# A change to a kernel

A Trainium2 kernel in Tile for eight cores. Each change is traced through the code before it is run; then its result is given, and at the end why.

## The inputs

From the reference program:

~~~python
D_MODEL = 1024
BATCH = 1
SEQ = 1024
DEPTH = 1
DEC_BATCH = 1
DEC_SEQ = 512
PAST_LEN = 128
MIX_WIDTH = D_MODEL
MLA_HEADS = 8
QK_NOPE = 64
QK_ROPE = 32
V_HEAD = 64
MLA_WIDTH = MLA_HEADS * V_HEAD
Q_LORA = 256
KV_LORA = 256
FNET_GROUPS = 4
FNET_WIDTH = MIX_WIDTH - MLA_WIDTH
FNET_GROUP_DIM = FNET_WIDTH // FNET_GROUPS
IN_COLS = Q_LORA + KV_LORA + QK_ROPE + FNET_WIDTH
D_FF = 2816
CONV_W = 3
ROPE_THETA = 10000.0
RMS_EPS = 1e-6
Q_BLOCK = 128
ATTN_SCALE = 1.0 / math.sqrt(QK_NOPE + QK_ROPE)
kernel_name = "hybrid_mla_fnet_convffn_encoder"
_drawn_inputs = setup_float32
def setup_float32(seed: int = 0) -> dict:
    key = jax.random.key(0)
    ks = jax.random.split(key, 20)
    f32 = jnp.float32
    def nrm(k, shape, fan_in):
        return jax.random.normal(k, shape, f32) * (fan_in ** -0.5)
    def gain(k, dim):
        return 1.0 + 0.02 * jax.random.normal(k, (DEPTH, dim), f32)
    return {
        "x_prompt": jax.random.normal(ks[0], (BATCH, SEQ, D_MODEL), f32),
        "x_sample": jax.random.normal(ks[1], (DEC_BATCH, DEC_SEQ, D_MODEL), f32),
        "g_pre_mix": gain(ks[2], D_MODEL),
        "w_in": nrm(ks[3], (DEPTH, D_MODEL, IN_COLS), D_MODEL),
        "g_q": gain(ks[4], Q_LORA),
        "w_uq": nrm(ks[5], (DEPTH, Q_LORA, MLA_HEADS * (QK_NOPE + QK_ROPE)), Q_LORA),
        "g_kv": gain(ks[6], KV_LORA),
        "w_ukv": nrm(ks[7], (DEPTH, KV_LORA, MLA_HEADS * (QK_NOPE + V_HEAD)), KV_LORA),
        "w_fnet": nrm(ks[8], (DEPTH, FNET_GROUPS, FNET_GROUP_DIM, FNET_GROUP_DIM), FNET_GROUP_DIM),
        "w_out": nrm(ks[9], (DEPTH, MIX_WIDTH, D_MODEL), MIX_WIDTH),
        "g_post_mix": gain(ks[10], D_MODEL),
        "g_pre_ffn": gain(ks[11], D_MODEL),
        "w_gate": nrm(ks[12], (DEPTH, D_MODEL, D_FF), D_MODEL),
        "w_up": nrm(ks[13], (DEPTH, D_MODEL, D_FF), D_MODEL),
        "conv_w": nrm(ks[14], (DEPTH, CONV_W, D_FF), CONV_W),
        "conv_b": 0.01 * jax.random.normal(ks[15], (DEPTH, D_FF), f32),
        "w_down": nrm(ks[16], (DEPTH, D_FF, D_MODEL), D_FF),
        "g_post_ffn": gain(ks[17], D_MODEL),
    }
def setup_float32(seed=0):
    import zlib
    import numpy as np
    out = dict(_drawn_inputs(seed))
    spreads = {}
    factors = {'g_pre_mix': 3.33,
     'g_q': 8.0,
     'g_kv': 8.0,
     'g_post_mix': 3.536,
     'g_pre_ffn': 3.388,
     'conv_b': 22.834,
     'g_post_ffn': 17.762}
    for name, (base, spread) in spreads.items():
        noise = np.random.default_rng([zlib.crc32(name.encode()), seed]).standard_normal(out[name].shape)
        drawn = base * np.exp(spread * noise) if base else spread * noise
        out[name] = __import__('jax').numpy.asarray(drawn.astype(out[name].dtype))
    for name, factor in factors.items():
        out[name] = (out[name] * factor).astype(out[name].dtype)
    return out
def setup_inputs():
    return {k: jnp.asarray(v).astype(jnp.bfloat16) for k, v in setup_float32(0).items()}
~~~

## The kernel

This version passes the check below. Parts that the changes do not touch are left out, as marked.

~~~python
import math
import ml_dtypes
import numpy as np
import concourse.bass as bass
from concourse import mybir
from concourse.libnrt import PhysicalAddress, get_dma_mask_from_physical, logical_to_physical_core_id
BF = mybir.dt.bfloat16
FH = mybir.dt.float16
F32 = mybir.dt.float32
ALU = mybir.AluOpType
AF = mybir.ActivationFunctionType
AX = mybir.AxisListType
ALL = ("core_a", "core_b", "hbm")
GROUPS = [list(range(8))]
EPS = 1e-6
NF = 22
MSCALE = 256.0
def input_shard_spec():
    return {
        "x_prompt": (None, ALL, None),
        "x_sample": (None, ALL, None),
        "w_uq": (None, None, ALL),
        "w_ukv": (None, None, ALL),
    }
def _tables():
    l = np.arange(128)
    a = 2 * np.pi * (np.outer(l, l) % 128) / 128
    sc = 1 / math.sqrt(128)
    ident = np.eye(128)
    cst = np.concatenate([ident, np.cos(a) * sc, -np.sin(a) * sc], 1).astype(np.float16)
    tp = np.zeros((8, 128, 8, 256), np.float16)
    ts = np.zeros((8, 128, 8, 128), np.float16)
    for r in range(8):
        k = np.arange(r * 128, r * 128 + 128)
        s = np.arange(1024).reshape(8, 128)
        a = 2 * np.pi * ((s[:, :, None] * k) % 1024) / 1024
        tp[r, :, :, :128] = (np.cos(a) / 32).transpose(1, 0, 2)
        tp[r, :, :, 128:] = (np.sin(a) / 32).transpose(1, 0, 2)
        k = np.arange(r * 64, r * 64 + 64)
        s = np.arange(512).reshape(8, 64)
        a = 2 * np.pi * ((s[:, :, None] * k) % 512) / 512
        for h in range(2):
            ts[r, h * 64 : h * 64 + 64, :, :64] = (np.cos(a) / math.sqrt(512)).transpose(1, 0, 2)
            ts[r, h * 64 : h * 64 + 64, :, 64:] = (np.sin(a) / math.sqrt(512)).transpose(1, 0, 2)
    tp = tp.reshape(8 * 128, 2048)
    ts = ts.reshape(8 * 128, 1024)
    pos = np.arange(1024, dtype=np.float32)
    inv = 10000.0 ** (-np.arange(0, 32, 2, dtype=np.float32) / 32)
    ang = (pos[:, None] * inv[None, :]).astype(np.float32).T
    c, s = np.cos(ang), np.sin(ang)
    rope = np.concatenate([c, c, -s, s], 0).astype(np.float16)
    rope_all = rope
    rope = np.concatenate([np.concatenate([rope[:, r * 128 : r * 128 + 128], rope[:, r * 64 : r * 64 + 64]], 1) for r in range(8)], 0)
    j = np.arange(128)
    pair = (j[:, None] % 64 == j[None, :] % 64).astype(np.float32)
    return cst, tp, ts, rope, pair, rope_all
def kernel(tc, ins, outs):
    nc = tc.nc
    cst, tp, ts, rope, pair, rope_all = _tables()
    d_cst = nc.inline_tensor(cst, "t_cst")
    d_tp = nc.inline_tensor(tp, "t_tp")
    d_ts = nc.inline_tensor(ts, "t_ts")
    d_rope = nc.inline_tensor(rope, "t_rope")
    d_rall = nc.inline_tensor(rope_all, "t_rall")
    d_pair = nc.inline_tensor(pair, "t_pair")
    pid = nc.partition_id()
    V, S, G, T, Y = nc.vector, nc.scalar, nc.gpsimd, nc.tensor, nc.sync
    x_p, x_s = ins["x_prompt"][0], ins["x_sample"][0]
    w_in, w_out = ins["w_in"][0], ins["w_out"][0]
    SYNC = mybir.DependencyInfo(mybir.DependencyClass.Sync, mybir.DependencyReason.DATA)
    def after(a, b):
        tc.add_manual_dep(a.ins, b.ins.name, SYNC, reason="gate")
    PEE, ACE, DVE, PLE = mybir.EngineType.PE, mybir.EngineType.Activation, mybir.EngineType.DVE, mybir.EngineType.Pool
# ... lines 74 to 76 left out
    ):
        def b1(name):
            return pp.tile([128, 512], F32, name=name, tag="b1", bufs=3)
        def b2(name):
            return pp.tile([128, 1024], F32, name=name, tag="b2", bufs=2)
        def bo(name):
            return pp.tile([128, 512], F32, name=name, tag="po", bufs=1)
        xr = keep.tile([128, 3, 512], BF, name="xr")
        gT = keep.tile([128, 108], F32, name="gT")
        gpm2 = keep.tile([128, 512], BF, name="gpm2")
        gpf2 = keep.tile([128, 512], BF, name="gpf2")
        cs = keep.tile([128, 384], FH, name="cs")
        pr = keep.tile([128, 128], F32, name="pr")
        eps = keep.tile([128, 1], F32, name="eps")
        ident = cs[:, 0:128]
        T9 = keep.tile([128, 9, 192], FH, name="T9")
        fT = keep.tile([128, 4, 192], FH, name="fT")
        x1 = keep.tile([128, 3, 512], F32, name="x1")
        h2 = keep.tile([128, 8, 196], FH, name="h2")
        hsend = keep.tile([128, 32], FH, name="hsend")
        hall = keep.tile([128, 10, 32], FH, name="hall")
        act = keep.tile([128, NF, 194], BF, name="act")
        wo = keep.tile([128, 8, 1024], BF, name="wo")
        wup = keep.tile([128, 8, 2816], BF, name="wup")
        scr = keep.tile([128, 1024], BF, name="scr")
        st = keep.tile([128, 32], F32, name="st")
        wz = keep.tile([128, 512], BF, name="wz")
        def rstd(dst, ssq, n, p=128):
            S.activation(dst, ssq, AF.Ln, scale=1.0 / n, bias=eps[0:p, :])
            S.activation(dst, dst, AF.Exp, scale=-0.5)
        def warm(n, bank=bo):
            d = bank("warm")
            for _ in range(n):
                T.matmul(d[:, 0:512], wz[:, 0:128], wz[:], start=True, stop=True)
        with tc.sbuf_pool(name="early", bufs=1) as ea:
            xp = ea.tile([128, 1024], BF, name="xp")
            xs = ea.tile([64, 1024], BF, name="xs")
            win = ea.tile([128, 8, 1056], BF, name="win")
            gr = ea.tile([108, 128], BF, name="gr")
            wkr = ea.tile([128, 8, 64], BF, name="wkr")
            hT = ea.tile([128, 8, 192], FH, name="hT")
            lat = ea.tile([128, 4, 192], FH, name="lat")
            lqa = ea.tile([128, 8, 384], FH, name="lqa")
            lkv = ea.tile([128, 8, 384], FH, name="lkv")
            krs = ea.tile([128, 192], FH, name="krs")
            kall = ea.tile([128, 8, 192], FH, name="kall")
            qall = ea.tile([128, 8, 128], FH, name="qall")
            rpg = ea.tile([128, 1024], FH, name="rpg")
            ub = ea.tile([128, 768], FH, name="ub")
            uall = ea.tile([128, 8, 768], FH, name="uall")
            tpt = ea.tile([128, 8, 256], FH, name="tpt")
            tst = ea.tile([128, 8, 128], FH, name="tst")
            rpo = ea.tile([128, 192], FH, name="rpo")
            wq = ea.tile([128, 2, 128], BF, name="wq")
            wkv = ea.tile([128, 2, 128], BF, name="wkv")
            wf = ea.tile([128, 4, 128], BF, name="wf")
            M12 = ea.tile([128, 2, 512], FH, name="M12")
            qs = ea.tile([128, 512], FH, name="qs")
            ks = ea.tile([128, 512], FH, name="ks")
            va = ea.tile([128, 12, 65], FH, name="va")
            ones = ea.tile([128, 128], BF, name="ones")
            asrc = ea.tile([64, 8, 192], FH, name="asrc")
            GH = [ea.tile([128, 512], FH, name=f"GH{i}") for i in range(3)]
            sq = scr[:, 0:768].rearrange("p (a t) -> p a t", a=4)
            rsb = ea.tile([128, 2, 192], F32, name="rsb")
            xnp = ea.tile([128, 1024], FH, name="xnp")
            xns = ea.tile([64, 1024], FH, name="xns")
            idb = ea.tile([128, 128], BF, name="idb")
            gatet = ea.tile([128, 8], FH, name="gatet")
            rtk = ea.tile([128, 2, 192], FH, name="rtk")
            mx = ea.tile([128, 12], F32, name="mx")
            mh = ea.tile([128, 4, 128], FH, name="mh")
            rc = ea.tile([128, 12], F32, name="rc")
            w3 = w_in.rearrange("(k p) n -> p k n", p=128)
            Y.dma_start(out=xp[:], in_=x_p)
            Y.dma_start(out=xs[:], in_=x_s)
            off = 0
            offs = {}
            Y.dma_start(out=cs[:], in_=d_cst[:, :])
            for n, cnt in (("g_pre_mix", 8), ("g_q", 2), ("g_kv", 2), ("g_pre_ffn", 8), ("conv_b", 22)):
                (Y if n == "g_pre_mix" else G).dma_start(out=gr[off : off + cnt, :], in_=ins[n][0].rearrange("(r c) -> r c", c=128))
                offs[n] = off
                off += cnt
            G.dma_start(out=gr[off : off + 66, :], in_=ins["conv_w"][0].rearrange("j (r c) -> (j r) c", c=128))
            offs["conv_w"] = off
            Y.dma_start(out=win[:, :, 256:544], in_=w3[:, :, 256:544])
            Y.dma_start(out=win[:, :, 0:256], in_=w3[:, :, 0:256])
            Y.dma_start(out=wkv[:], in_=ins["w_ukv"][0].rearrange("(c p) n -> p c n", p=128))
            Y.dma_start(out=wq[:, :, 0:96], in_=ins["w_uq"][0].rearrange("(c p) n -> p c n", p=128))
            Y.dma_start(out=rpo[64:128, :], in_=d_rope[bass.ds(pid * 64, 64), :])
            Y.dma_start(out=win[:, :, 544:1056], in_=w3[:, :, 544:1056])
            Y.dma_start(out=rpg[64:128, :], in_=d_rall[:, :])
            Y.dma_start(out=wf[:], in_=ins["w_fnet"][0].rearrange("g l d -> l g d"))
            with tc.manual_schedule(engines={PEE, ACE, DVE}):
                S.preload_act_table_set("natural_log_exp_and_others")
                V.memset(wz[:], 0.0)
                V.memset(eps[:], EPS)
                V.memset(ones[:], 1.0 / 256)
                G.memset(kall[96:128, :, :], MSCALE)
                G.memset(ks[96:128, :], MSCALE)
                G.memset(va[:, :, 64:65], 1.0)
                G.memset(mh[:], 0.0)
                G.memset(act[:, :, 128:130], 0.0)
                G.memset(hall[:], 0.0)
                warm(10)
                S.activation(scr[:], xp[:], AF.Square, accum_out=st[:, 0:1])
                rstd(st[:, 0:1], st[:, 0:1], 1024)
                V.scalar_tensor_tensor(xns[:], xs[:], 1.0, xs[:], ALU.mult, ALU.mult, accum_out=st[0:64, 1:2])
                rstd(st[0:64, 1:2], st[0:64, 1:2], 1024, 64)
                V.tensor_copy(idb[:], ident)
                gps = b1("gps")
                gpsb = gps[:].bitcast(BF)
                V.tensor_scalar(xnp[:], xp[:], st[:, 0:1], None, ALU.mult)
                V.tensor_scalar(xns[:], xs[:], st[0:64, 1:2], None, ALU.mult)
                T.transpose(gpsb[:, 0:8], gr[0:8, :], idb[0:8, 0:8])
                V.tensor_copy(gT[:, 0:8], gpsb[:, 0:8])
                for xn, P, c0 in ((xnp, 128, 0), (xns, 64, 128)):
                    tps = b1("tps")
                    tv = tps[:].bitcast(FH).rearrange("p (k t) -> p k t", k=8)[:, :, 0:P]
                    for k in range(8):
                        T.transpose(tv[:, k, :], xn[:, k * 128 : (k + 1) * 128], cs[0:P, 0:P])
                    if P == 128:
                        V.tensor_tensor(hT[:, :, 0:128], tv, gT[:, 0:8].unsqueeze(2).to_broadcast([128, 8, 128]), ALU.mult)
                    else:
                        for k in range(4):
                            S.activation(hT[:, k, 128:192], tv[:, k, :], AF.Copy, scale=gT[:, k : k + 1])
                        V.tensor_tensor(hT[:, 4:8, 128:192], tv[:, 4:8, :], gT[:, 4:8].unsqueeze(2).to_broadcast([128, 4, 64]), ALU.mult)
                warm(4)
                G.tensor_copy(wkr[:, :, 0:32], win[:, :, 512:544])
                G.tensor_copy(wkr[:, :, 32:48], win[:, :, 528:544])
                G.tensor_copy(wkr[:, :, 48:64], win[:, :, 512:528])
                G.tensor_copy(wq[:, :, 96:112], wq[:, :, 80:96])
                G.tensor_copy(wq[:, :, 112:128], wq[:, :, 64:80])
                lps = {}
                def lat_mm(w, i):
                    if i == 0:
                        lps[w] = b1("pl")
                    for k in range(8):
                        T.matmul(lps[w][:, i * 192 : i * 192 + 192], win[:, k, (2 * w + i) * 128 : (2 * w + i) * 128 + 128],
                                 hT[:, k, :], start=k == 0, stop=k == 7)
                    if i == 1:
                        S.activation(sq[:, 2 * w : 2 * w + 2, :], lps[w][:, 0:384].rearrange("p (i t) -> p i t", i=2), AF.Square)
                def lat_norm(w):
                    ms = bo("ms")
                    for i in range(2):
                        T.matmul(ms[:, 0:192], ones[:], sq[:, 2 * w + i, :], start=i == 0, stop=i == 1)
                    rstd(rsb[:, w, :], ms[:, 0:192], 1)
                    for i in range(2):
                        V.scalar_tensor_tensor(lat[:, 2 * w + i, :], lps[w][:, i * 192 : i * 192 + 192],
                                               gT[:, 8 + 2 * w + i : 9 + 2 * w + i], rsb[:, w, :], ALU.mult, ALU.mult)
                gps1 = b1("gps1")
                gps1b = gps1[:].bitcast(BF)
                T.transpose(gps1b[:, 0:12], gr[0:12, :], idb[0:12, 0:12])
                V.tensor_copy(gT[:, 8:12], gps1b[:, 8:12])
            pTs, atk = {}, {}
            lkvv = lkv[:].rearrange("p r (c t) -> p r c t", c=2)
            lqav = lqa[:].rearrange("p r (c t) -> p r c t", c=2)
            def krope():
                pk = b1("pkr")
                for k in range(8):
                    T.matmul(pk[64:128, 0:192], wkr[:, k, :], hT[:, k, :], start=k == 0, stop=k == 7)
                V.tensor_tensor(rtk[64:128, 0, :], pk[64:128, 0:192], rpo[64:128, :], ALU.mult)
                V.tensor_tensor(krs[64:96, :], rtk[64:96, 0, :], rtk[96:128, 0, :], ALU.add)
            pus_ = {}
            def u_mm(k0, k1):
                if k0 == 0:
                    pus_["p"] = b2("pu")
                for k in range(k0, k1):
                    T.matmul(pus_["p"][:, 0:512], hT[:, k, 0:128], win[:, k, 544:1056], start=k == 0, stop=k == 7)
                if k1 == 8:
                    S.activation(ub[:, 0:512], pus_["p"][:, 0:512], AF.Copy)
            def us_mm():
                pus = b2("pus")
                for k in range(8):
                    for h in range(2):
                        T.matmul(pus[h * 64 : h * 64 + 64, 0:256], hT[:, k, 128:192],
                                 win[:, k, 544 + h * 256 : 800 + h * 256], start=k == 0, stop=k == 7)
                S.activation(ub[:, 512:768], pus[:, 0:256], AF.Copy)
            def gains():
                gps2 = b1("gps2")
                gps2b = gps2[:].bitcast(BF)
                T.transpose(gps2b[:, 0:108], gr[:], idb[0:108, 0:108])
                V.tensor_copy(gT[:, 12:108], gps2b[:, 12:108])
            def k_mm():
                pk = [b1("pkk"), b1("pkk")]
                for c in range(2):
                    for h in range(2):
                        T.matmul(pk[h][h * 64 : h * 64 + 64, :].rearrange("p (r t) -> p r t", r=4), wkv[:, c, 0:64],
                                 lkvv[:, h * 4 : h * 4 + 4, c, 0:128], start=c == 0, stop=c == 1)
                S.activation(kall[0:64, 0:4, 0:128], pk[0][0:64, :].rearrange("p (r t) -> p r t", r=4), AF.Copy)
                V.tensor_copy(kall[0:64, 4:8, 0:128], pk[1][64:128, :].rearrange("p (r t) -> p r t", r=4))
            def ks_mm():
                pk = b1("pks")
                for c in range(2):
                    T.matmul(pk[0:64, :].rearrange("p (r t) -> p r t", r=8), wkv[:, c, 0:64], lkvv[:, :, c, 128:192], start=c == 0, stop=c == 1)
                S.activation(ks[0:64, :], pk[0:64, :], AF.Copy)
            def v_mm():
                pvv = b2("pv")
                for r in range(8):
                    for c in range(2):
                        T.matmul(pvv[:, r * 64 : r * 64 + 64], lkvv[:, r, c, 0:128], wkv[:, c, 64:128], start=c == 0, stop=c == 1)
                S.activation(va[:, 0:8, 0:64], pvv[:, 0:512].rearrange("p (r d) -> p r d", r=8), AF.Copy)
            def vs_mm():
                pvv = b2("pvs")
                for r in range(8):
                    h = r % 2
                    for c in range(2):
                        T.matmul(pvv[h * 64 : h * 64 + 64, r // 2 * 64 : r // 2 * 64 + 64], lkvv[:, r, c, 128:192], wkv[:, c, 64:128],
                                 start=c == 0, stop=c == 1)
                S.activation(va[:, 8:12, 0:64], pvv[:, 0:256].rearrange("p (r d) -> p r d", r=4), AF.Copy)
            def q_mm(i):
                pn, pq = b1("pqn"), (bo if i == 1 else b1)("pqr")
                t = 8 if i == 2 else 4
                dst = qs if i == 2 else qall[:, 4 * i : 4 * i + 4, :].rearrange("p r t -> p (r t)")
                pos = slice(512 * (i % 2), 512 * (i % 2) + 512)
                for c in range(2):
                    rhs = lqav[:, :, c, 128:192] if i == 2 else lqav[:, 4 * i : 4 * i + 4, c, 0:128]
                    T.matmul(pq[64:128, :].rearrange("p (r t) -> p r t", r=t), wq[:, c, 64:128], rhs, start=c == 0, stop=c == 1)
                    T.matmul(pn[0:64, :].rearrange("p (r t) -> p r t", r=t), wq[:, c, 0:64], rhs, start=c == 0, stop=c == 1)
                rtq = ea.tile([128, 512], FH, name="rtq", bufs=3)
                if i == 0:
                    V.tensor_tensor(rtq[64:128, :], pq[64:128, :], rpg[64:128, pos], ALU.mult)
                    S.activation(dst[0:64, :], pn[0:64, :], AF.Copy)
                else:
                    qraw = ea.tile([128, 512], F32, name="qraw", bufs=2)
                    S.activation(qraw[64:128, :], pq[64:128, :], AF.Copy)
                    G.tensor_tensor(rtq[64:128, :], qraw[64:128, :], rpg[64:128, pos], ALU.mult)
                    S.activation(dst[0:64, :], pn[0:64, :], AF.Copy)
                qadd[i] = (dst[64:96, :], rtq)
            qadd = {}
            def q_add(i):
                dst, rtq = qadd[i]
                V.tensor_tensor(dst, rtq[64:96, :], rtq[96:128, :], ALU.add)
            def pass1(j):
                s1 = b2("s1")
                for h in range(2):
                    T.matmul(s1[:, h * 512 : h * 512 + 512].rearrange("p (r t) -> p r t", r=4), qall[0:96, j, :],
                             kall[0:96, h * 4 : h * 4 + 4, 0:128], start=True, stop=True)
                V.reduce_max(mx[:, j : j + 1], s1[:], AX.X)
            def pass1s(i):
                s1 = b2("s1s")
                for h in range(2):
                    T.matmul(s1[:, h * 512 : h * 512 + 512], qs[0:96, (2 * i + h) * 128 : (2 * i + h) * 128 + 128], ks[0:96, :], start=True, stop=True)
                V.reduce_max(mx[:, 8 + 2 * i : 10 + 2 * i], s1[:].rearrange("p (h k) -> p h k", h=2), AX.X)
            def m12():
                for i in range(2):
                    pm = b1("pm12")
                    T.matmul(pm[:], cs[:, 128 + i * 128 : 256 + i * 128], wf[:].rearrange("l g d -> l (g d)"), start=True, stop=True)
                    S.activation(M12[:, i, :], pm[:], AF.Copy)
            qn = lambda ch: 2 if ch < 4 else 4
            def mhs(ch):
                j = ch * 2
                V.tensor_scalar(mh[:, ch % 2 * 2 : ch % 2 * 2 + qn(ch), 96:97], mx[:, j : j + qn(ch)].unsqueeze(2), -1.0 / MSCALE, None, ALU.mult)
            def maxrow(ch):
                pr96 = bo("pr96")
                for qt in range(qn(ch)):
                    T.matmul(pr96[:, qt * 128 : qt * 128 + 128], mh[:, ch % 2 * 2 + qt, :], ident, start=True, stop=True)
                if ch < 4:
                    S.activation(qall[96:97, 2 * ch : 2 * ch + 2, :], pr96[96:97, 0:256].rearrange("p (r t) -> p r t", r=2), AF.Copy)
                else:
                    S.activation(qs[96:97, :], pr96[96:97, :], AF.Copy)
            s2s = {}
            def pass2s_mm(i):
                s2s[i] = b2("s2s")
                for j in range(2):
                    kt = 2 * i + j
                    T.matmul(s2s[i][:, j * 512 : j * 512 + 512], ks[0:97, kt * 128 : kt * 128 + 128], qs[0:97, :], start=True, stop=True)
            def pass2s_exp(i):
                if i == 0:
                    pTs[4] = ea.tile([128, 4, 512], FH, name="pT", tag="pT", bufs=3)
                S.activation(pTs[4][:, 2 * i : 2 * i + 2, :].rearrange("p k q -> p (k q)"), s2s[i][:], AF.Exp, scale=1.0 / math.sqrt(96.0))
            def pass2(ch, i):
                if i == 0:
                    pTs[ch] = ea.tile([128, 8, 256], FH, name="pT", tag="pT", bufs=3)
                s2 = b1("s2")
                for j in range(2):
                    T.matmul(s2[:, j * 256 : j * 256 + 256].rearrange("p (r t) -> p r t", r=2), kall[0:97, 2 * i + j, 0:128],
                             qall[0:97, 2 * ch : 2 * ch + 2, :], start=True, stop=True)
                S.activation(pTs[ch][:, 2 * i : 2 * i + 2, :].rearrange("p k q -> p (k q)"), s2[:], AF.Exp, scale=1.0 / math.sqrt(96.0))
            def pv(ch):
# ... lines 357 to 366 left out
                atk[ch] = ea.tile([128, n, 64], FH, name="atk", tag=f"atk{n}", bufs=6 - n)
                V.tensor_tensor(atk[ch][:], pov[:, :, 0:64], rcv.to_broadcast([128, n, 64]), ALU.mult)
            def tr(c0, c1):
                pt = (b1 if c0 == 4 else bo)("pt")
                tiles = [(ch, qt) for ch in range(c0, c1) for qt in range(0, qn(ch), 2)]
# ... lines 372 to 387 left out
            def fa(part, g0, g1):
                if g0 == 0:
                    pgs[part] = b1("pg")
                for g in range(g0, g1):
                    for r in range(8):
                        T.matmul(pgs[part][:, g * 128 : g * 128 + 128].rearrange("p (a t) -> p a t", a=2), uall[:, r, g * 128 : g * 128 + 128],
                                 tpt[:, r, :].rearrange("p (a t) -> p a t", a=2)[:, :, part * 64 : part * 64 + 64], start=r == 0, stop=r == 7)
            def fa_out(part):
                S.activation(GH[part][:], pgs[part][:, 0:512], AF.Copy)
            def fas(g):
                if g == 0:
                    pgs["s"] = b2("pgs")
                pg = pgs["s"]
                for r in range(8):
                    for h in range(2):
                        T.matmul(pg[:, h * 512 + g * 128 : h * 512 + g * 128 + 128], uall[h * 64 : h * 64 + 64, r, 512 + g * 128 : 640 + g * 128],
                                 tst[h * 64 : h * 64 + 64, r, :], start=r == 0, stop=r == 7)
            def fas_out():
                S.activation(GH[2][:].rearrange("p (h n) -> p h n", h=2), pgs["s"][:].rearrange("p (h n) -> p h n", h=2)[:, :, 0:256], AF.Copy)
            def fb(part):
                pf = (bo if part == 2 else b1)("pf")
                for g in range(4):
                    for i in range(2):
                        T.matmul(pf[:, g * 64 : g * 64 + 64], M12[:, i, g * 128 : g * 128 + 128], GH[part][:, g * 128 + i * 64 : g * 128 + i * 64 + 64],
                                 start=i == 0, stop=i == 1)
                V.tensor_copy(fT[:, :, part * 64 : part * 64 + 64], pf[:, 0:256].rearrange("p (g t) -> p g t", g=4))
            def a2a(c, d):
                with tc.collective(replica_groups=GROUPS, shared_outs=[T9[0:64, 1:9, c:d], T9[64:128, 0:8, c:d]], sems=1) as cc:
                    (rv,) = cc.sems
                    i1 = cc.remote_dma_broadcast_einops(T9[0:64, 1:9, c:d], asrc[:, :, c:d], remote_sem=rv, rearrange="R p S f -> S p R f")
                    i2 = cc.remote_dma_broadcast_einops(T9[64:128, 0:8, c:d], asrc[:, :, c:d], remote_sem=rv, rearrange="R p S f -> S p R f")
                    cc.wait_inc(rv, i1 + i2, acquire=[T9[:, :, c:d]])
            lh = lambda k, a, b: T9[:, 2 * k + 1, a:b] if k < 4 else fT[:, k - 4, a:b]
            A0 = (0, 64, 130)
            H0 = (1, 65, 131)
            gpre = gT[:, 12:20]
            def sq_sum(src, c):
                S.activation(scr[:, 0:512], src, AF.Square, accum_out=st[:, c : c + 1])
            def pair_sum(c, p2):
                T.matmul(p2, pr[:], st[:, c : c + 1], start=True, stop=True)
            pms, sbs, hns, tms = {}, {}, {}, {}
            def mix(g, k0, k1):
                if k0 == 0:
                    pms[g] = b1("pm")
                for k in range(k0, k1):
                    for h in range(2):
                        T.matmul(pms[g][h * 64 : h * 64 + 64, :], lh(k, g * 64, g * 64 + 64), wo[:, k, h * 512 : h * 512 + 512],
                                 start=k == 0, stop=k == 7)
            def sA(g):
                sq_sum(pms[g][:], 2 + 4 * g)
            def pA(g):
                sbs["a", g] = bo("sba")[:, 0:1]
                pair_sum(2 + 4 * g, sbs["a", g])
            def rA(g):
                rstd(st[:, 3 + 4 * g : 4 + 4 * g], sbs["a", g], 1024)
            def tA(g):
                tms[g] = ea.tile([128, 512], F32, name="tmp", bufs=2)
                V.tensor_tensor(tms[g][:], pms[g][:], gpm2[:], ALU.mult)
            def resid(g):
                V.scalar_tensor_tensor(x1[:, g, :], tms[g][:], st[:, 3 + 4 * g : 4 + 4 * g], xr[:, g, :], ALU.mult, ALU.add)
            def sB(g):
                sq_sum(x1[:, g, :], 4 + 4 * g)
            def pB(g):
                sbs["b", g] = bo("sbb")[:, 0:1]
                pair_sum(4 + 4 * g, sbs["b", g])
            def rB(g):
                rstd(st[:, 5 + 4 * g : 6 + 4 * g], sbs["b", g], 1024)
            def hnorm(g):
                hns[g] = ea.tile([128, 512], FH, name="hn", bufs=2)
                V.tensor_scalar(hns[g][:], x1[:, g, :], st[:, 5 + 4 * g : 6 + 4 * g], None, ALU.mult)
            def trans(g):
                if g == 0:
                    sbs["t"] = b2("sbt")
                tv = sbs["t"][:].bitcast(FH)[:, g * 512 : g * 512 + 512].rearrange("p (j h t) -> p j h t", j=4, h=2)
                for j in range(4):
                    T.transpose(tv[:, j].rearrange("p h t -> p (h t)"), hns[g][:, j * 128 : j * 128 + 128], ident)
                V.tensor_tensor(h2[:, :, H0[g] : H0[g] + 64].rearrange("p (h j) t -> p j h t", h=2), tv,
                                gpre.rearrange("p (h j) -> p j h", h=2).unsqueeze(3).to_broadcast([128, 4, 2, 64]), ALU.mult)
            pue = {}
            def up(g, f0, f1):
                for f in range(f0, f1):
                    if f % 8 == 0:
                        pus2[g] = b1("pu2")
                    for k in range(8):
                        T.matmul(pus2[g][:, (f % 8) * 64 : (f % 8) * 64 + 64], wup[:, k, f * 128 : f * 128 + 128], h2[:, k, H0[g] : H0[g] + 64],
                                 start=k == 0, stop=k == 7)
                    pue[g, f // 8] = pus2[g]
            def upo(g, i):
                n = min(8, NF - 8 * i)
                S.activation(act[:, 8 * i : 8 * i + n, A0[g] : A0[g] + 64], pue[g, i][:, 0 : n * 64].rearrange("p (f t) -> p f t", t=64), AF.Copy)
            with tc.manual_schedule(engines={PEE, ACE, DVE, PLE}):
                with tc.collective(replica_groups=GROUPS, shared_outs=[lkv[:], kall[64:96, :, :], lqa[:], uall[:]], sems=4) as cc:
                    s_kv, s_kr, s_q, s_u = cc.sems
                    ag = "R p f -> S p R f"
                    lat_mm(1, 0)
                    lat_mm(1, 1)
                    lat_mm(0, 0)
                    lat_norm(1)
                    i_kv = cc.remote_dma_broadcast_einops(lkv[:], lat[:, 2:4, :].rearrange("p c t -> p (c t)"), remote_sem=s_kv, repeat=ag)
                    lat_mm(0, 1)
                    krope()
                    i_kr = cc.remote_dma_broadcast_einops(kall[64:96, :, :], krs[64:96, :], remote_sem=s_kr, repeat=ag)
                    lat_norm(0)
                    i_q = cc.remote_dma_broadcast_einops(lqa[:], lat[:, 0:2, :].rearrange("p c t -> p (c t)"), remote_sem=s_q, repeat=ag)
                    u_mm(0, 8)
                    us_mm()
                    i_u = cc.remote_dma_broadcast_einops(uall[:], ub[:], remote_sem=s_u, repeat=ag)
                    cc.wait_inc(s_kv, i_kv, acquire=[lkv[:]])
                    cc.wait_inc(s_kr, i_kr, acquire=[kall[64:96, :, :]])
                    G.tensor_copy(ks[64:96, :].rearrange("p (r t) -> p r t", r=8), kall[64:96, :, 128:192])
                    gains()
                    m12()
                    k_mm()
                    ks_mm()
                    v_mm()
                    vs_mm()
                    cc.wait_inc(s_q, i_q, acquire=[lqa[:]])
                    q_mm(0)
                    q_add(0)
                    q_mm(1)
                    q_mm(2)
                    warm(1, b2)
                    cc.wait_inc(s_u, i_u, acquire=[uall[:]])
                gate1 = G.tensor_copy(gatet[:, 0:1], uall[:, 7, 0:1])
                wup3 = ins["w_up"][0].rearrange("(k p) n -> p k n", p=128)
                after(Y.dma_start(out=tpt[:].rearrange("p r k -> p (r k)"), in_=d_tp[bass.ds(pid * 128, 128), :]), gate1)
                after(Y.dma_start(out=tst[:].rearrange("p r k -> p (r k)"), in_=d_ts[bass.ds(pid * 128, 128), :]), gate1)
                after(Y.dma_start(out=wo[:], in_=w_out.rearrange("(k p) n -> p k n", p=128)), gate1)
                gm = ins["g_post_mix"]
                gf = ins["g_post_ffn"]
                after(Y.dma_start(out=pr[:], in_=d_pair[:, :]), gate1)
                for h in range(2):
                    after(Y.dma_start(out=xr[h * 64 : h * 64 + 64, 0:2, :], in_=x_p[:, h * 512 : h * 512 + 512].rearrange("(g t) n -> t g n", t=64)), gate1)
                    after(Y.dma_start(out=xr[h * 64 : h * 64 + 64, 2, :], in_=x_s[:, h * 512 : h * 512 + 512]), gate1)
                    after(Y.dma_start(out=gpm2[h * 64 : h * 64 + 64, :], in_=gm[0:1, h * 512 : h * 512 + 512].to_broadcast([64, 512])), gate1)
                for c in range(2):
                    after(Y.dma_start(out=wup[:, :, c * 256 : c * 256 + 256], in_=wup3[:, :, c * 256 : c * 256 + 256]), gate1)
                pass1(0)
                pass1(1)
                mhs(0)
                q_add(1)
                warm(2)
                pass1(2)
                warm(2)
                maxrow(0)
                pass1(3)
# ... lines 534 to 574 left out
                def load_up(a, b, gate):
                    for c in range(a, b):
                        wups.append(Y.dma_start(out=wup[:, :, c * 256 : c * 256 + 256], in_=wup3[:, :, c * 256 : c * 256 + 256]))
                        after(wups[-1], wups[-4] if c > a + 2 else gate)
                load_up(2, 7, gate2)
                fa(0, 2, 3)
                maxrow(4)
                fa(0, 3, 4)
                fa_out(0)
                pass2s_mm(0)
                pass2s_exp(0)
                fa(1, 0, 1)
                fb(0)
# ... lines 588 to 606 left out
                for h in range(2):
                    after(Y.dma_start(out=gpf2[h * 64 : h * 64 + 64, :], in_=gf[0:1, h * 512 : h * 512 + 512].to_broadcast([64, 512])), wups[-2])
                fb(1)
                fas(0)
# ... lines 611 to 651 left out
        with tc.sbuf_pool(name="late", bufs=1, reuse_waits="tile") as la:
            wga = la.tile([128, 8, 2816], BF, name="wga")
            wga3 = ins["w_gate"][0].rearrange("(k p) n -> p k n", p=128)
            for c in range(11):
                wups.append(Y.dma_start(out=wga[:, :, c * 256 : c * 256 + 256], in_=wga3[:, :, c * 256 : c * 256 + 256]))
                after(wups[-1], wups[-4])
            wd = la.tile([128, NF, 1024], BF, name="wd")
# ... lines 659 to 677 left out
            def gate_a(f):
                pg2 = (bo if f % 4 == 3 else b1)("pg2")
                for k in range(8):
                    T.matmul(pg2[:, 0:196], wga[:, k, f * 128 : f * 128 + 128], h2[:, k, :], start=k == 0, stop=k == 7)
                cv = cvs[f] = la.tile([128, 194], F32, name="cv", bufs=3)
                S.activation(cv[:], pg2[:, 1:195], AF.Identity, scale=cw(1, f), bias=cb(f))
                V.scalar_tensor_tensor(cv[:], pg2[:, 0:194], cw(0, f), cv[:], ALU.mult, ALU.add)
                V.scalar_tensor_tensor(cv[:], pg2[:, 2:196], cw(2, f), cv[:], ALU.mult, ALU.add)
            def gate_b(f):
                ge = la.tile([128, 194], BF, name="ge", bufs=3)
                S.activation(ge[:], cvs[f][:], AF.Gelu_apprx_tanh)
                G.tensor_tensor(act[:, f, :], ge[:], act[:, f, :], ALU.mult)
            with tc.manual_schedule(engines={PEE, ACE, DVE}):
# ... lines 691 to 697 left out
                def down(g, f0, f1):
                    if f0 == 0:
                        pds[g] = b2("pd")
                    for f in range(f0, f1):
                        for h in range(2):
                            T.matmul(pds[g][h * 64 : h * 64 + 64, 0:512], act[:, f, A0[g] : A0[g] + 64], wd[:, f, h * 512 : h * 512 + 512],
                                     start=f == 0, stop=f == NF - 1)
                def finish(g):
                    pd = pds[g]
                    tmp = la.tile([128, 512], F32, name="tmp", bufs=2)
                    yb = la.tile([128, 2, 256], BF, name="yb", bufs=3)
# ... lines 709 to 743 left out
~~~

## The check

Each version is built for the chip and then run in the instruction-level simulator with its race detector on. The run must end, and the outputs must be finite and agree with the reference within bounds. A version can fail by a data race, a semaphore race, a deadlock, NaN or inf, wrong values, a read of memory that it has not written, or a refusal by the build. The simulator fills memory that was never written with NaN and refuses most reads of bytes that still belong to an earlier tile. Tile gives a tile its slot at its first write; tiles of one tag take their slots in the order in which the code first writes them, while other ready work may be reordered; a deadlock over slots is found when the kernel is built. The race detector takes semaphore waits and drains, with what follows from them, as order. Queue order serves between TensorE's matmuls and transposes, except in the row-tile case below; on another engine it does not order a compute instruction's write after an earlier compute instruction's read, whatever the distance. It also counts as data races, when nothing orders them, two engines on one PSUM bank and 32-partition quadrant, reads included; two matmuls from different row tiles of one tiling mode into one bank and quadrant; and two Pool instructions in which different Q7 cores both read or both write the same 16 partitions, the cores being counted from each operand's start partition. A wait on an engine's compute instruction covers its earlier compute instructions. Most reads of SBUF or PSUM bytes last written under another tensor's name are refused, padding included.

## Change 1, to the kernel above

~~~diff
--- before.py
+++ after.py
@@ -57,6 +57,7 @@
 def kernel(tc, ins, outs):
     nc = tc.nc
     cst, tp, ts, rope, pair, rope_all = _tables()
+    d_idb = nc.inline_tensor(np.eye(128).astype(ml_dtypes.bfloat16), "t_idb")
     d_cst = nc.inline_tensor(cst, "t_cst")
     d_tp = nc.inline_tensor(tp, "t_tp")
     d_ts = nc.inline_tensor(ts, "t_ts")
@@ -118,6 +119,10 @@
             lat = ea.tile([128, 4, 192], FH, name="lat")
             lqa = ea.tile([128, 8, 384], FH, name="lqa")
             lkv = ea.tile([128, 8, 384], FH, name="lkv")
+            ones32 = ea.tile([128, 128], F32, name="ones32")
+            dE = ea.tile([128, 192], F32, name="dE")
+            rsx = ea.tile([128, 192], F32, name="rsx")
+            rpx = ea.tile([128, 192], F32, name="rpx")
             krs = ea.tile([128, 192], FH, name="krs")
             kall = ea.tile([128, 8, 192], FH, name="kall")
             qall = ea.tile([128, 8, 128], FH, name="qall")
@@ -139,8 +144,6 @@
             GH = [ea.tile([128, 512], FH, name=f"GH{i}") for i in range(3)]
             sq = scr[:, 0:768].rearrange("p (a t) -> p a t", a=4)
             rsb = ea.tile([128, 2, 192], F32, name="rsb")
-            xnp = ea.tile([128, 1024], FH, name="xnp")
-            xns = ea.tile([64, 1024], FH, name="xns")
             idb = ea.tile([128, 128], BF, name="idb")
             gatet = ea.tile([128, 8], FH, name="gatet")
             rtk = ea.tile([128, 2, 192], FH, name="rtk")
@@ -148,11 +151,11 @@
             mh = ea.tile([128, 4, 128], FH, name="mh")
             rc = ea.tile([128, 12], F32, name="rc")
             w3 = w_in.rearrange("(k p) n -> p k n", p=128)
+            Y.dma_start(out=idb[:], in_=d_idb[:, :])
             Y.dma_start(out=xp[:], in_=x_p)
             Y.dma_start(out=xs[:], in_=x_s)
             off = 0
             offs = {}
-            Y.dma_start(out=cs[:], in_=d_cst[:, :])
             for n, cnt in (("g_pre_mix", 8), ("g_q", 2), ("g_kv", 2), ("g_pre_ffn", 8), ("conv_b", 22)):
                 (Y if n == "g_pre_mix" else G).dma_start(out=gr[off : off + cnt, :], in_=ins[n][0].rearrange("(r c) -> r c", c=128))
                 offs[n] = off
@@ -163,10 +166,10 @@
             Y.dma_start(out=win[:, :, 0:256], in_=w3[:, :, 0:256])
             Y.dma_start(out=wkv[:], in_=ins["w_ukv"][0].rearrange("(c p) n -> p c n", p=128))
             Y.dma_start(out=wq[:, :, 0:96], in_=ins["w_uq"][0].rearrange("(c p) n -> p c n", p=128))
+            Y.dma_start(out=pr[:], in_=d_pair[:, :])
             Y.dma_start(out=rpo[64:128, :], in_=d_rope[bass.ds(pid * 64, 64), :])
+            Y.dma_start(out=cs[:], in_=d_cst[:, :])
             Y.dma_start(out=win[:, :, 544:1056], in_=w3[:, :, 544:1056])
-            Y.dma_start(out=rpg[64:128, :], in_=d_rall[:, :])
-            Y.dma_start(out=wf[:], in_=ins["w_fnet"][0].rearrange("g l d -> l g d"))
             with tc.manual_schedule(engines={PEE, ACE, DVE}):
                 S.preload_act_table_set("natural_log_exp_and_others")
                 V.memset(wz[:], 0.0)
@@ -179,35 +182,33 @@
                 G.memset(act[:, :, 128:130], 0.0)
                 G.memset(hall[:], 0.0)
                 warm(10)
-                S.activation(scr[:], xp[:], AF.Square, accum_out=st[:, 0:1])
-                rstd(st[:, 0:1], st[:, 0:1], 1024)
-                V.scalar_tensor_tensor(xns[:], xs[:], 1.0, xs[:], ALU.mult, ALU.mult, accum_out=st[0:64, 1:2])
-                rstd(st[0:64, 1:2], st[0:64, 1:2], 1024, 64)
-                V.tensor_copy(idb[:], ident)
+                V.memset(ones32[:], 1.0)
+                V.memset(dE[:, 128:192], 0.0)
                 gps = b1("gps")
                 gpsb = gps[:].bitcast(BF)
-                V.tensor_scalar(xnp[:], xp[:], st[:, 0:1], None, ALU.mult)
-                V.tensor_scalar(xns[:], xs[:], st[0:64, 1:2], None, ALU.mult)
                 T.transpose(gpsb[:, 0:8], gr[0:8, :], idb[0:8, 0:8])
                 V.tensor_copy(gT[:, 0:8], gpsb[:, 0:8])
-                for xn, P, c0 in ((xnp, 128, 0), (xns, 64, 128)):
+                S.activation(scr[:], xp[:], AF.Square, accum_out=st[:, 0:1])
+                for x, P, c0 in ((xp, 128, 0), (xs, 64, 128)):
                     tps = b1("tps")
-                    tv = tps[:].bitcast(FH).rearrange("p (k t) -> p k t", k=8)[:, :, 0:P]
+                    tv = tps[:].bitcast(BF).rearrange("p (k t) -> p k t", k=8)[:, :, 0:P]
                     for k in range(8):
-                        T.transpose(tv[:, k, :], xn[:, k * 128 : (k + 1) * 128], cs[0:P, 0:P])
-                    if P == 128:
-                        V.tensor_tensor(hT[:, :, 0:128], tv, gT[:, 0:8].unsqueeze(2).to_broadcast([128, 8, 128]), ALU.mult)
-                    else:
-                        for k in range(4):
-                            S.activation(hT[:, k, 128:192], tv[:, k, :], AF.Copy, scale=gT[:, k : k + 1])
-                        V.tensor_tensor(hT[:, 4:8, 128:192], tv[:, 4:8, :], gT[:, 4:8].unsqueeze(2).to_broadcast([128, 4, 64]), ALU.mult)
-                warm(4)
+                        T.transpose(tv[:, k, :], x[:, k * 128 : (k + 1) * 128], idb[0:P, 0:P])
+                    V.tensor_tensor(hT[:, :, c0 : c0 + P], tv, gT[:, 0:8].unsqueeze(2).to_broadcast([128, 8, P]), ALU.mult)
+                S.activation(scr[0:64, :], xs[:], AF.Square, accum_out=st[0:64, 1:2])
+                V.tensor_scalar(st[:, 20:22], st[:, 0:2], EPS / 1024, EPS * EPS, ALU.mult, ALU.add)
+                V.tensor_scalar(dE[:, 0:128], idb[:], st[:, 20:21], None, ALU.mult)
+                V.tensor_scalar(dE[0:64, 128:192], idb[0:64, 0:64], st[0:64, 21:22], None, ALU.mult)
+                rstd(st[:, 0:2], st[:, 0:2], 1024)
+                warm(3)
+                def add_eps(dst):
+                    T.matmul(dst[:, 0:192], ones32[:], dE[:], start=True, stop=False)
                 G.tensor_copy(wkr[:, :, 0:32], win[:, :, 512:544])
                 G.tensor_copy(wkr[:, :, 32:48], win[:, :, 528:544])
                 G.tensor_copy(wkr[:, :, 48:64], win[:, :, 512:528])
                 G.tensor_copy(wq[:, :, 96:112], wq[:, :, 80:96])
                 G.tensor_copy(wq[:, :, 112:128], wq[:, :, 64:80])
-                lps = {}
+                lps, lats = {}, {}
                 def lat_mm(w, i):
                     if i == 0:
                         lps[w] = b1("pl")
@@ -216,13 +217,18 @@
                                  hT[:, k, :], start=k == 0, stop=k == 7)
                     if i == 1:
                         S.activation(sq[:, 2 * w : 2 * w + 2, :], lps[w][:, 0:384].rearrange("p (i t) -> p i t", i=2), AF.Square)
+                mss = {}
+                def lat_eps(w):
+                    mss[w] = (b2 if w else bo)("ms")
+                    add_eps(mss[w])
                 def lat_norm(w):
-                    ms = bo("ms")
+                    ms = mss[w]
                     for i in range(2):
-                        T.matmul(ms[:, 0:192], ones[:], sq[:, 2 * w + i, :], start=i == 0, stop=i == 1)
-                    rstd(rsb[:, w, :], ms[:, 0:192], 1)
+                        T.matmul(ms[:, 0:192], ones[:], sq[:, 2 * w + i, :], start=False, stop=i == 1)
+                    S.activation(rsb[:, w, :], ms[:, 0:192], AF.Ln)
+                    S.activation(rsb[:, w, :], rsb[:, w, :], AF.Exp, scale=-0.5)
                     for i in range(2):
-                        V.scalar_tensor_tensor(lat[:, 2 * w + i, :], lps[w][:, i * 192 : i * 192 + 192],
+                        lats[w] = V.scalar_tensor_tensor(lat[:, 2 * w + i, :], lps[w][:, i * 192 : i * 192 + 192],
                                                gT[:, 8 + 2 * w + i : 9 + 2 * w + i], rsb[:, w, :], ALU.mult, ALU.mult)
                 gps1 = b1("gps1")
                 gps1b = gps1[:].bitcast(BF)
@@ -235,7 +241,7 @@
                 pk = b1("pkr")
                 for k in range(8):
                     T.matmul(pk[64:128, 0:192], wkr[:, k, :], hT[:, k, :], start=k == 0, stop=k == 7)
-                V.tensor_tensor(rtk[64:128, 0, :], pk[64:128, 0:192], rpo[64:128, :], ALU.mult)
+                V.tensor_tensor(rtk[64:128, 0, :], pk[64:128, 0:192], rpx[64:128, :], ALU.mult)
                 V.tensor_tensor(krs[64:96, :], rtk[64:96, 0, :], rtk[96:128, 0, :], ALU.add)
             pus_ = {}
             def u_mm(k0, k1):
@@ -244,14 +250,14 @@
                 for k in range(k0, k1):
                     T.matmul(pus_["p"][:, 0:512], hT[:, k, 0:128], win[:, k, 544:1056], start=k == 0, stop=k == 7)
                 if k1 == 8:
-                    S.activation(ub[:, 0:512], pus_["p"][:, 0:512], AF.Copy)
+                    S.activation(ub[:, 0:512], pus_["p"][:, 0:512], AF.Copy, scale=st[:, 0:1])
             def us_mm():
                 pus = b2("pus")
                 for k in range(8):
                     for h in range(2):
                         T.matmul(pus[h * 64 : h * 64 + 64, 0:256], hT[:, k, 128:192],
                                  win[:, k, 544 + h * 256 : 800 + h * 256], start=k == 0, stop=k == 7)
-                S.activation(ub[:, 512:768], pus[:, 0:256], AF.Copy)
+                S.activation(ub[:, 512:768], pus[:, 0:256], AF.Copy, scale=st[:, 22:23])
             def gains():
                 gps2 = b1("gps2")
                 gps2b = gps2[:].bitcast(BF)
@@ -480,15 +486,25 @@
                     s_kv, s_kr, s_q, s_u = cc.sems
                     ag = "R p f -> S p R f"
                     lat_mm(1, 0)
+                    lat_eps(1)
+                    eb = b2("eb")
+                    T.matmul(eb[:, 0:192], ones32[:], dE[:], start=True, stop=True)
+                    T.matmul(eb[:, 512:513], pr[0:64, :], st[0:64, 1:2], start=True, stop=True)
+                    S.activation(rsx[64:128, :], eb[64:128, 0:192], AF.Ln, scale=1.0 / EPS)
+                    S.activation(rsx[64:128, :], rsx[64:128, :], AF.Exp, scale=-0.5)
+                    V.tensor_copy(st[:, 22:23], eb[:, 512:513])
+                    G.tensor_tensor(rpx[64:128, :], rpo[64:128, :], rsx[64:128, :], ALU.mult)
                     lat_mm(1, 1)
                     lat_mm(0, 0)
                     lat_norm(1)
                     i_kv = cc.remote_dma_broadcast_einops(lkv[:], lat[:, 2:4, :].rearrange("p c t -> p (c t)"), remote_sem=s_kv, repeat=ag)
                     lat_mm(0, 1)
+                    lat_eps(0)
                     krope()
                     i_kr = cc.remote_dma_broadcast_einops(kall[64:96, :, :], krs[64:96, :], remote_sem=s_kr, repeat=ag)
                     lat_norm(0)
                     i_q = cc.remote_dma_broadcast_einops(lqa[:], lat[:, 0:2, :].rearrange("p c t -> p (c t)"), remote_sem=s_q, repeat=ag)
+                    after(Y.dma_start(out=rpg[64:128, :], in_=d_rall[:, :]), lats[0])
                     u_mm(0, 8)
                     us_mm()
                     i_u = cc.remote_dma_broadcast_einops(uall[:], ub[:], remote_sem=s_u, repeat=ag)
@@ -515,7 +531,7 @@
                 after(Y.dma_start(out=wo[:], in_=w_out.rearrange("(k p) n -> p k n", p=128)), gate1)
                 gm = ins["g_post_mix"]
                 gf = ins["g_post_ffn"]
-                after(Y.dma_start(out=pr[:], in_=d_pair[:, :]), gate1)
+                after(Y.dma_start(out=wf[:], in_=ins["w_fnet"][0].rearrange("g l d -> l g d")), gate1)
                 for h in range(2):
                     after(Y.dma_start(out=xr[h * 64 : h * 64 + 64, 0:2, :], in_=x_p[:, h * 512 : h * 512 + 512].rearrange("(g t) n -> t g n", t=64)), gate1)
                     after(Y.dma_start(out=xr[h * 64 : h * 64 + 64, 2, :], in_=x_s[:, h * 512 : h * 512 + 512]), gate1)
~~~

### Trace

1. The diff, hunk by hunk.
 - `d_idb`: a bf16 identity in DRAM.
 - New early tiles `ones32` [128,128], `dE`, `rsx`, `rpx` [128,192], all F32. `xnp` and `xns` go.
 - Loads: `idb` comes by DMA first; `cs` moves later; `pr` moves up from behind `gate1`; the early loads of `rpg` and `wf` are removed.
 - Prologue: transposes take raw `xp` and `xs` in bf16 through `idb`; `scr` takes both squares; `st` columns 0, 1, 20, 21 are used; `dE` is filled; `add_eps` is defined.
 - `lat_norm` is split. `lat_eps` opens `ms` in tag `b2` for w=1 and in `po` for w=0; `lats` records instructions.
 - `krope` multiplies by `rpx`; the `ub` copies take scales `st[:, 0:1]` and `st[:, 22:23]`.
 - Collective: `eb` in tag `b2`, then `rsx`, `st[:, 22:23]`, `rpx`; `rpg` is loaded behind `lats[0]`.
 - After `gate1`: the load of `pr` is replaced by the load of `wf`.

2. Space. Removed per partition are `xnp` at 2048 bytes and `xns` at 2048. Added are 512 + 3·768 = 2816. The early pool shrinks, so space raises no question.

3. `idb`. Its old writer, `V.tensor_copy(idb[:], ident)`, is gone. The new writer is `Y.dma_start(out=idb[:], in_=d_idb[:, :])`, ahead of the first read in `T.transpose(gpsb[:, 0:8], gr[0:8, :], idb[0:8, 0:8])`. It is all 128×128 bf16, and Tile orders the read after the DMA. The dtypes of data and identity are both bf16, and the output view is bitcast to BF, which suits a transpose.

4. Transposed slices. For `xp`, `tv` has row pitch 128 elements of bf16, 8·128·2 = 2048 bytes, one bank. For `xs` P=64, so the output uses 64 of each 128. `x[:, k*128:...]` has 64 rows and gives 128 output partitions by 64 columns. `hT[:, :, 128:192]` is written whole by one VectorE op, so the ScalarE half has no leftover reader or writer.

5. Statistics. `S.activation(scr[:], xp[:], AF.Square, accum_out=st[:, 0:1])` writes column 0 on 128 partitions. `S.activation(scr[0:64, :], xs[:], AF.Square, accum_out=st[0:64, 1:2])` writes column 1 on partitions 0 to 63, since `xs` has 64 rows. Next comes `V.tensor_scalar(st[:, 20:22], st[:, 0:2], EPS / 1024, EPS * EPS, ALU.mult, ALU.add)`. This reads 128 partitions × columns 0 and 1. Who writes `st[64:128, 1:2]` before that?
 The declaration `st = keep.tile([128, 32], F32, name="st")` writes nothing. The memsets printed from the opening of the manual schedule to this line name `wz`, `eps`, `ones`, `kall`, `ks`, `va`, `mh`, `act`, `hall`, and the new `ones32` and `dE`. None names `st`. The first-phase writers are only the two `accum_out` operands.
 So 64 words at partitions 64 to 127 of column 1 are read unwritten. The old code was exact here: `rstd(st[0:64, 1:2], st[0:64, 1:2], 1024, 64)` kept to 64 partitions.

6. Could the read be harmless because the result is unused? The later uses are `st[0:64, 21:22]` and `st[0:64, 1:2]`, so the bad rows of the results do not feed outputs. The read itself still happens on all 128 lanes, and memory never written holds NaN. `rstd(st[:, 0:2], st[:, 0:2], 1024)` repeats the same read on ScalarE. The unprinted lines cannot help: the gap before the tile definitions precedes `st`, and the later gaps come after this point in program order.

7. `wf`. The only load left is `after(Y.dma_start(out=wf[:], ...), gate1)`. Its reader is `m12`, through `T.matmul(pm[:], cs[:, 128 + i * 128 : 256 + i * 128], wf[:]...)`. `m12()` is called in the collective block between `gains()` and `k_mm()`, and the diff leaves that call alone. `gate1` is created after the block closes, and the DMA after it. In program order the matmul reads `wf` before any writer exists, so Tile has no read-after-write edge to draw; it would draw the DMA as a later overwrite. Both trips i=0 and i=1 read 128×512 unwritten bf16 values, and `M12` would feed every `fb`. This is a second read of unwritten memory, with real consequences for `fT`.

8. Is `rpg` hit the same way? Its DMA stands after `lat_norm(0)` and before `q_mm(0)`, which is the first printed reader, at `rpg[64:128, pos]`. `lats[0]` has been set by then, so writer precedes reader.

9. PSUM. `ms` for w=1 and `eb` take the two `b2` slots. The next `b2` tile is `pu`, after `lat_norm(1)` has read `ms`, so the slot can be released. `ms` for w=0 holds the single `po` slot from `lat_eps(0)` to `lat_norm(0)`, and `krope` uses `b1`, so no cycle arises. `eb[:, 0:192]` and `eb[:, 512:513]` lie in different banks, and each matmul has `start=True`.

10. Accumulation in `ms`. `add_eps` is `start=True, stop=False` over columns 0 to 191 and 128 partitions; the two `ones` matmuls follow with `start=False` on the same columns. The Trainium skill's PSUM page has a first matmul clear the bits, set them and overwrite, and later ones add where the bits are set, so the sum is kept. No other matmul goes into that bank between.

11. Arithmetic. The sum of `dE` down the partitions gives EPS·(mean x²+EPS) per token. Adding it to the mean of squares of the unnormalised latent and taking power −½ equals the two norms in sequence. `rsx` with `scale=1.0 / EPS` recovers the token's own rstd for the rope part. `pr[0:64, :]` copies the 64 sample values to both halves, giving `st[:, 22:23]`. These are consistent.

12. `rpx`. `G.tensor_tensor(rpx[64:128, :], rpo[64:128, :], rsx[64:128, :], ALU.mult)` has SBUF operands only, and all of partitions 64 to 127 are written before `krope` reads them.

13. Weighing. Two faults of one kind stand: the read of `st[64:128, 1]` in the prologue, and `m12` reading `wf` ahead of its only load. The `st` read comes first and occurs on every schedule. The forecast is a refusal for reading memory never written.

Verdict before the run: it reads memory that it has not written, or goes out of bounds (chance of passing: 3 in 100).

### Result

The version read memory that it had not written, or went out of bounds.

~~~text
concourse.bass_interp.WorkerFailure: Worker process crashed during simulation: 1 (exit code 1), 2 (exit code 1), 3 (exit code 1), 4 (exit code 1), 5 (exit code 1), 6 (exit code 1), 7 (exit code 1), 8 (exit code 1)
Worker 1 raised RuntimeError: Attempt to read data for sbuf tensor st_124 (id: 23) accessed memory that's partially uninitialized
(The other workers' errors are in this exception's `raised`, and on stderr.)
~~~

## Trying a fix

Step 5 found this fault: the message's `st_124` is `st`, and its uninitialized part is `st[64:128, 1:2]`. Step 7 found the same slip in `wf`. The patch zeroes the former and moves the load of `wf` ahead of `m12()`, still off the early queue.

~~~diff
--- before.py
+++ after.py
@@ -184,4 +184,5 @@
                 warm(10)
                 V.memset(ones32[:], 1.0)
+                V.memset(st[64:128, 1:2], 0.0)
                 V.memset(dE[:, 128:192], 0.0)
                 gps = b1("gps")
@@ -505,4 +506,5 @@
                     lat_norm(0)
                     i_q = cc.remote_dma_broadcast_einops(lqa[:], lat[:, 0:2, :].rearrange("p c t -> p (c t)"), remote_sem=s_q, repeat=ag)
+                    after(Y.dma_start(out=wf[:], in_=ins["w_fnet"][0].rearrange("g l d -> l g d")), lats[0])
                     after(Y.dma_start(out=rpg[64:128, :], in_=d_rall[:, :]), lats[0])
                     u_mm(0, 8)
@@ -532,5 +534,4 @@
                 gm = ins["g_post_mix"]
                 gf = ins["g_post_ffn"]
-                after(Y.dma_start(out=wf[:], in_=ins["w_fnet"][0].rearrange("g l d -> l g d")), gate1)
                 for h in range(2):
                     after(Y.dma_start(out=xr[h * 64 : h * 64 + 64, 0:2, :], in_=x_p[:, h * 512 : h * 512 + 512].rearrange("(g t) n -> t g n", t=64)), gate1)
~~~

The memset and the two `accum_out` writes together cover both columns of `st` before the 128-partition reads; a zero row gives a finite logarithm through `eps`. `wf` is now written before `m12()` in program order, and its wait on `lats[0]` points backwards, so no cycle arises. No tile is added. The remaining risk is a second fault behind the first, such as a Pool hazard at `rpx` or a bound on the values; it looks modest. Chance of passing: 82 in 100.

The patched version passed the check.

The pass confirms that no unwritten read is left and that the two edits hold together; neither was tested alone, and nothing was run on a chip. The memset of `st` only quiets the check, since no output used those rows. The `wf` move is a cure, but it gives up the load's place behind `gate1`. Calling `m12()` after the gated load would also put the writer ahead of the reader.

## Why change 1 failed

The rule comes from the stated check: most reads of memory that was never written are refused, these two among them, whether or not the result is used. Before the change, the row bounds `st[0:64, 1:2]` and an ungated load of `wf` ahead of `m12()` kept these lines safe.

For `st` the fault is the checker's only: each lane is independent, as the Trainium skill's VectorE page says, so a chip would compute unused numbers. For `wf` a chip would have multiplied stale bytes (not run).

The trace in hindsight. Step 5 decided it: 128 partitions read, 64 written in column 1. Step 6 rightly found the bad rows unused by the outputs. Step 7's `wf` fault was not reached by the first run; it rests on the printed order of the call and the load, and no run showed it alone. Recounted: 2048 + 2048 bytes removed against 512 + 3·768 = 2816 added; 64 words unwritten; two `b2` slots.

The first result leaves the PSUM banks, accumulation and arithmetic of steps 9 to 11 untested; the patched version, which keeps those lines, passed. Steps 5 and 8 rest on printed lines only.

To carry over. When two statistics of different row counts are merged into one instruction over both columns, check that every partition of each column has a writer; when a load is moved behind a gate, check that every reader's call stands after it.
